# A change to a kernel

A Trainium2 kernel in raw Bass. Each change is traced through the code before it is run; then its result is given, and at the end why.

## The inputs

From the reference program:

~~~python
D_MODEL = 1024
BATCH = 1
SEQ = 256
DEPTH = 1
SB_WIDTH = D_MODEL // 2
SB_HEAD_DIM = 64
SB_HEADS = SB_WIDTH // SB_HEAD_DIM
SB_BLOCK = 128
HGRN_WIDTH = D_MODEL // 2
HGRN_HEAD_DIM = 128
HGRN_HEADS = HGRN_WIDTH // HGRN_HEAD_DIM
HGRN_CHUNK = 64
N_EXPERTS = 32
TOP_K = 4
D_FF = D_MODEL
SWIGLU_ALPHA = 1.702
SWIGLU_LIMIT = 7.0
EXPERT_BLOCK = 128
DEEPNORM_ALPHA = (2 * DEPTH) ** 0.25
DEEPNORM_BETA = (8 * DEPTH) ** -0.25
LN_EPS = 1e-5
RMS_EPS = 1e-6
IN_SPLITS = (SB_WIDTH, SB_WIDTH, SB_WIDTH, HGRN_WIDTH, HGRN_WIDTH, HGRN_WIDTH, HGRN_WIDTH, D_MODEL, D_MODEL)
IN_WIDTH = sum(IN_SPLITS)
D_CONV = D_MODEL
CONV_A_WIDTH = 3
EXPAND = 2
D_INNER = EXPAND * D_MODEL
HEAD_DIM = 64
N_HEADS = D_INNER // HEAD_DIM
N_GROUPS = 4
D_STATE = 128
SSD_CONV_WIDTH = 4
CHUNK = 128
D_XBC = D_INNER + 2 * N_GROUPS * D_STATE
D_FF_2 = 2816
FFN_CONV_WIDTH = 3
N_IN = 2 * D_MODEL + 3 * D_CONV + D_INNER + D_XBC + N_HEADS
EPS = 1e-5
DT_MIN = 1e-3
DT_MAX = 1e-1
def setup_inputs(seed=0):
    out = dict(first_inputs(seed))
    for name, value in second_inputs(seed + 1).items():
        if name != "x":
            out[name + "_2"] = value
    return out
def setup_inputs(seed=0):
    import zlib
    import numpy as np
    out = dict(_drawn_inputs(seed))
    spreads = {}
    factors = {'hgrn_lb_logits': 8.0,
     'hgrn_norm_g': 4.742,
     'router_b': 4.801,
     'expert_b_up': 8.0,
     'expert_b_down': 8.0,
     'ssd_conv_b_2': 4.252,
     'd_skip_2': 8.0,
     'ssd_norm_w_2': 5.812,
     'norm_ffn_w_2': 4.445,
     'ffn_conv_b_2': 6.36,
     'final_norm_w_2': 2.781}
    for name, (base, spread) in spreads.items():
        noise = np.random.default_rng([zlib.crc32(name.encode()), seed]).standard_normal(out[name].shape)
        drawn = base * np.exp(spread * noise) if base else spread * noise
        out[name] = __import__('jax').numpy.asarray(drawn.astype(out[name].dtype))
    for name, factor in factors.items():
        out[name] = (out[name] * factor).astype(out[name].dtype)
    return out
~~~

## The kernel

This version passes the check below. Parts that the changes do not touch are left out, as marked.

~~~python
from collections import namedtuple
from contextlib import ExitStack
import numpy as np
import concourse.bass as bass
from concourse import mybir
from concourse.alu_op_type import AluOpType as ALU
FP32 = mybir.dt.float32
F32R = mybir.dt.float32r
INT32 = mybir.dt.int32
ACT = mybir.ActivationFunctionType
LOG_EXP = "natural_log_exp_and_others"
AX = mybir.AxisListType
P = 128
T = 256
TT = T // P
D = 1024
KD = D // P
COLS = 256
RING = 3
SB_HEADS, SB_DIM = 8, 64
# ... lines 21 to 29 stand in the diff
LN_EPS, HG_EPS, RMS_EPS = 1e-5, 1e-6, 1e-5
NEG = -1.0e30
# ... lines 32 to 57 left out
        self.eng, self.sem, self.n = eng, sem, 0
# ... lines 59 to 62 left out
    def wait(self, n=None):
        self.eng.wait_ge(self.sem, self.n if n is None else n)
class Stream:
    def __init__(self, s, sem, name, w_hi, w_lo):
        self.s, self.w_hi, self.w_lo = s, w_hi, w_lo
        self.full = s.raw_full[name]
        self.hi_done = sem(f"{name}_hi_done")
        self.lo_done = sem(f"{name}_lo_done")
        self.gemm_done = sem(f"{name}_gemm_done")
    def load(self, sp, q, s, src, kt, cols):
        n = 3 * q + s
        if not (isinstance(q, int) and q == 0):
            sp.wait_ge(self.lo_done, n - 2)
        dst = self.s.raw[:, s, 0:kt * cols].rearrange("p (k n) -> p k n", k=kt)
        sp.dma_start(dst, src).then_inc(self.full[s], 16)
    def hi(self, act, q, s, size, gemms=None):
        act.wait_ge(self.full[s], 16 * (q + 1))
        if gemms is not None:
            act.wait_ge(self.gemm_done, gemms)
# ... lines 82 to 86 left out
    def w(self, s, kt, cols):
        return (self.w_hi[:, s, 0:kt * cols].rearrange("p (k n) -> p k n", k=kt),
                self.w_lo[:, s, 0:kt * cols].rearrange("p (k n) -> p k n", k=kt))
class FrontStream:
    SLOTS = RING + 1
    def __init__(self, s, sem, w_hi, spare, spare_low):
        self.full, self.w_hi = s.raw_full["m1"], w_hi
        self.slots = [s.raw[:, i, :] for i in range(RING)] + [spare[:, :]]
        self.low_slots = [s.raw_low[:, i, :] for i in range(RING)] + [spare_low[:, :]]
        self.hi_done, self.lo_done, self.gemm_done = sem("m1_hi_done"), sem("m1_lo_done"), sem("m1_gemm_done")
# ... lines 97 to 100 left out
    def load(self, sp, n, src, kt, cols, gemms=None):
        if gemms is not None:
            sp.wait_ge(self.gemm_done, gemms)
        dst = self.raw(n)[:, 0:kt * cols].rearrange("p (k n) -> p k n", k=kt)
        sp.dma_start(dst, src).then_inc(self.full[n % self.SLOTS], 16)
    def hi(self, act, n, gemms=None):
        act.wait_ge(self.full[n % self.SLOTS], 16 * (n // self.SLOTS + 1))
        if gemms is not None:
            act.wait_ge(self.gemm_done, gemms)
        act.activation(self.w_hi[:, n % RING, :], self.raw(n), ACT.Copy).then_inc(self.hi_done, 1)
    def lo(self, dve, n):
        dve.wait_ge(self.hi_done, n + 1)
        dve.tensor_tensor(self.low(n), self.raw(n), self.w_hi[:, n % RING, :].bitcast(FP32), ALU.subtract).then_inc(self.lo_done, 1)
    def w(self, n, kt, cols):
        return (self.w_hi[:, n % RING, 0:kt * cols].rearrange("p (k n) -> p k n", k=kt),
                self.low(n)[:, 0:kt * cols].rearrange("p (k n) -> p k n", k=kt))
def product3(pe, out, lhs, rhs, start, stop, shared=False):
    (ah, al), (bh, bl) = lhs, rhs
    pe.matmul(out, lhsT=ah, rhs=bh, start=start, stop=False, skip_group_check=shared)
    pe.matmul(out, lhsT=ah, rhs=bl, start=False, stop=False, skip_group_check=shared)
    return pe.matmul(out, lhsT=al, rhs=bh, start=False, stop=stop, skip_group_check=shared)
def features_out(pe, bank, w, x, j, kt, first=True, last=True, wait_k=None):
    shared = not (first and last)
    for t in range(2):
        for k in range(kt):
            c = slice((2 * j + t) * P, (2 * j + t + 1) * P)
            if wait_k and t == 0:
                wait_k(k)
# ... lines 129 to 144 stand in the diff
        if last and t == 0:
            m.then_inc(tile_done, 1)
    m.then_inc(unit_done, 1)
class LayerNorm:
    def __init__(self, dve, own, h, stats, mv, var_ready, rstd_ready, g, b, h_ready):
        self.dve, self.own, self.h, self.stats, self.mv = dve, own, h, stats, mv
        self.var_ready, self.rstd_ready, self.g, self.b, self.h_ready = var_ready, rstd_ready, g, b, h_ready
# ... lines 152 to 164 left out
    def scale(self, t):
        self.own.wait()
        self.dve.wait_ge(self.rstd_ready, t + 1)
        self.dve.scalar_tensor_tensor(out=self.h[:, t, :], in0=self.h[:, t, :], scalar=self.mv[:, t, 3:4], in1=self.b,
                                      op0=ALU.mult, op1=ALU.add).then_inc(self.h_ready, 1)
def inverse_root(act, own, dst, tmp, src, scale, bias, signal):
    own.add(act.activation(tmp, src, ACT.Ln, scale=scale, bias=bias))
    own.wait()
    act.activation(dst, tmp, ACT.Exp, scale=-0.5).then_inc(signal, 1)
def mixer1(nc, A, s, out_dbg=None):
    with ExitStack() as ctx:
# ... lines 176 to 178 left out
        def sem(name):
            sems.append(nc.alloc_semaphore(name))
            return sems[-1]
        sb_hi, sb_lo = sb("sb_hi", [P, 4, T], F32R), sb("sb_lo", [P, 4, T], F32R)
        hg_hi, hg_lo = sb("hg_hi", [P, 4, T], F32R), sb("hg_lo", [P, 4, T], F32R)
        x_hi, x_lo = sb("x_hi", [P, KD, T], F32R), sb("x_lo", [P, KD, T], F32R)
        w_hi = sb("m1_w_hi", [P, RING, KD * COLS], F32R)
        with nc.sbuf_tensor("m1_spare_low", [P, KD * COLS], F32R) as spare_low:
# ... lines 187 to 193 left out
        v_tok = in_place(early, 0, TT, 512)
        i_tok = in_place(early, 6656, TT, 512)
# ... lines 196 to 204 left out
        top, cnt = sb("top8", [P, TT, 8]), sb("route_cols", [P, 16])
        alpha_identity, gate_t = sb("alpha_identity", [P, P]), sb("gate_t", [N_EXPERTS, T])
# ... lines 207 to 226 left out
        st = FrontStream(s, sem, w_hi, spare, spare_low)
        evacuated = [sem(f"m1_evacuated{i}") for i in range(2)]
# ... lines 229 to 238 left out
            "f_ready", "lf_ready", "q_tanh", "e_args", "e_ready", "qk_ready", "lv_mm", "lv_tmp", "lv_add", "cross_out"))
        o_mm, o_copy, o_square, ms_mm, rstd_ready, o_gated, hg_hi_done, hg_done = (sem(n) for n in (
# ... lines 241 to 253 stand in the diff
        NB_UNITS, NO_UNITS = 4, 4
        bank_of_unit = list(range(NW)) + [NW + 2 * i for i in range(NB_UNITS)] + [NW + 8 + i for i in range(NO_UNITS)]
        gemms_after = [b + 1 for b in range(NW)] + [NW + 2 * i + 2 for i in range(NB_UNITS)] + [NW + 8 + i + 1 for i in range(NO_UNITS)]
        N_UNITS = NW + NB_UNITS + NO_UNITS
        HT_BANK, SPARE = (4, 5, 6, 7), 4
        def wait_bank(pe, b):
            if b >= 2:
                pe.wait_ge(evacuated[b % 2], b // 2)
        half_unit = lambda i: slice(i * KD * COLS // 2, (i + 1) * KD * COLS // 2)
        s.alpha_identity, s.gate_t, s.g_ready, s.first_h_ready = alpha_identity, gate_t, g_ready, h_ready
        def split_hi(act, n):
            if n < N_UNITS:
                st.hi(act, n, gemms_after[n - RING] if n >= RING else None)
# ... lines 267 to 269 left out
        def load_slot(sp, n, src, kt, cols):
            st.load(sp, n, src, kt, cols, gemms_after[n - st.SLOTS] if n >= st.SLOTS else None)
        def sync(sp):
            sp.dma_start(s.con[:, 0, :], A["constants"][:, 0:P]).then_inc(identity_loaded, 16)
            for t in range(TT):
# ... lines 275 to 286 stand in the diff
                        src = A[name]
# ... lines 288 to 297 left out
                    sp.dma_start(s.bias_rows[:, :], b_up).then_inc(bias_loaded, 16)
# ... lines 299 to 305 stand in the diff
                load_slot(sp, NW + u, w[:, :, 512 * c:512 * c + 512], 4, 512)
            def load_out(u):
                c, kh = u // 2, u % 2
                w = A["w_out"][0].rearrange("(k p) n -> p k n", p=P)
                load_slot(sp, NW + NB_UNITS + u, w[:, 4 * kh:4 * kh + 4, 512 * c:512 * c + 512], 4, 512)
# ... lines 311 to 323 left out
            sp.wait_ge(st.gemm_done, gemms_after[NW + NB_UNITS + 1])
            s.load_expert_unit(sp, 0, 0)
            sp.wait_ge(st.gemm_done, gemms_after[NW + NB_UNITS + 2])
            s.load_expert_unit(sp, 6, 1)
            sp.wait_ge(st.gemm_done, gemms_after[NW + NB_UNITS + 3])
            s.load_expert_unit(sp, 5, 0)
# ... lines 330 to 336 stand in the diff
            pool.memset(Q, 0.0).then_inc(levels_zero, 1)
# ... lines 338 to 344 left out
        def scalar(act):
            own = Count(act, act_own)
            for c in range(4):
                act.wait_ge(tr_done, c + 1)
                act.activation(x_hi[:, 2 * c:2 * c + 2, :].rearrange("p a t -> p (a t)"), s.bank[2 + c][:, :], ACT.Copy).then_inc(tr_hi, 1)
            act.wait_ge(st.full[0], 16)
# ... lines 351 to 354 left out
            def evac(n, dst, func, scale=1.0):
                act.wait_ge(st.gemm_done, gemms_after[n])
                act.activation(dst, s.bank[n % 2][:, :], func, scale=scale).then_inc(evacuated[n % 2], 1)
                split_hi(act, n + 3)
# ... lines 359 to 382 left out
            evac(0, pair(q_t, 0), ACT.Copy, SB_DIM ** -0.5)
            evac(1, pair(q_t, 1), ACT.Copy, SB_DIM ** -0.5)
            evac(2, pair(k_t, 0), ACT.Copy)
# ... lines 386 to 394 stand in the diff
            act.wait_ge(cols_ready, 2)
            act.activation(lb[:, 2:4, :], lb[:, 0:2, :], ACT.Exp).then_inc(cols_ready, 1)
            for c in range(2):
                evac(6 + c, pair(hk, c), ACT.Sigmoid)
# ... lines 399 to 402 left out
            for c in range(2):
                act.wait_ge(st.gemm_done, 9 + c)
# ... lines 405 to 412 stand in the diff
                j = n - 12
# ... lines 414 to 438 left out
            for c in range(4):
                act.wait_ge(hgr_out, c + 1)
                act.activation(pair(x_hi, c), pair(gates, c), ACT.Copy, scale=0.5).then_inc(merged_hi, 1)
# ... lines 442 to 453 left out
            for t in range(TT):
                act.wait_ge(top_ready, t + 1)
                act.activation(rt[:, t, 0, :], lg[:, t, :], ACT.Exp, bias=cnt[:, t:t + 1]).then_inc(ex_ready, 1)
        def vector(dve):
# ... lines 458 to 466 left out
            dve.tensor_scalar(alpha_identity[:, :], C("identity"), DEEPNORM_ALPHA, None, op0=ALU.mult).then_inc(alpha_ready, 1)
# ... lines 468 to 543 left out
            def exponent_args(j):
                if j == 0:
                    last = hb[:, :, P - 1:P].to_broadcast([P, 4, P])
# ... lines 547 to 559 left out
            for j in range(10):
# ... lines 561 to 582 left out
                if 2 <= j:
# ... lines 584 to 589 left out
                    for c in range(2):
# ... lines 591 to 598 left out
                        else:
                            dst = tmp[:, 512 * c:512 * c + 512].rearrange("p (b t) -> p b t", b=4)
# ... lines 601 to 651 left out
            def top_mask(t):
# ... lines 653 to 659 left out
                dve.tensor_scalar(cnt[:, t:t + 1], top[:, t, 0:1], -1.0, None, op0=ALU.mult).then_inc(top_ready, 1)
# ... lines 661 to 669 left out
                dve.scalar_tensor_tensor(out=mask, in0=rank, scalar=cnt[:, 4 + t:5 + t], in1=ge, op0=ALU.is_le, op1=ALU.mult).then_inc(mask_ready, 1)
            def first_slots(t):
# ... lines 672 to 675 left out
                dve.tensor_scalar(s.onehot[:, t, :], C("stack_iota")[:, SLOTS:P], s.slot[:, t, 0:1], None, op0=ALU.is_equal).then_inc(s.first_onehot, 1)
            dve.wait_ge(out_first, 2)
            centred_rows(0)
            dve.wait_ge(st.gemm_done, NW + 12)
# ... lines 680 to 702 left out
            step(dve.tensor_tensor(cnt[:, 15:16], cnt[:, 14:15], cnt[:, 13:14], ALU.add))
            own.wait()
            for t in range(TT):
                dve.tensor_scalar(s.gate[:, t, :], rt[:, t, 0, :], cnt[:, 8 + t:9 + t], None, op0=ALU.mult).then_inc(g_ready, 1)
# ... lines 707 to 713 stand in the diff
        def tensor(pe):
            pe.wait_ge(identity_loaded, 16)
# ... lines 716 to 720 left out
                    if t == 1 and k % 2:
                        m.then_inc(tr_done, 1)
# ... lines 723 to 734 stand in the diff
                for hh in range(4):
                    h = 4 * g + hh
                    r = slice(64 * (h % 2), 64 * (h % 2) + 64)
# ... lines 738 to 753 left out
            def pv(g):
# ... lines 755 to 757 left out
                pe.wait_ge(evacuated[0], 3)
                pe.wait_ge(evacuated[1], 3)
# ... lines 760 to 767 left out
            def first_gemm():
                hi, lo = st.w(0, KD, COLS)
# ... lines 770 to 782 left out
                m.then_inc(st.gemm_done, 1)
# ... lines 784 to 870 left out
            pe.wait_ge(alpha_ready, 1)
# ... lines 872 to 889 left out
            def keep_clock(n, bank):
                for i in range(n):
                    pe.matmul(s.bank[bank][:, 0:256], lhsT=C("identity"), rhs=s.con[:, 1:3, :].rearrange("p n c -> p (n c)"), start=True, stop=True)
# ... lines 893 to 906 left out
            keep_clock(1, 7)
            router(0)
# ... lines 909 to 926 stand in the diff
    DVE_STEPS = 5 + 2 * 2
    with ExitStack() as ctx:
# ... lines 929 to 931 left out
        def sem(name):
            sems.append(nc.alloc_semaphore(name))
            return sems[-1]
        sb("late_units_place", [P, PLACES - 4, KD * 512])
        bias_t = s.bias_t
        places, full, load = s.expert_places, s.expert_full, s.load_expert_unit
        up_rows = s.raw[:, 2, 0:1024].rearrange("p (b n) -> p b n", b=2)
        y_rows, g_rows = s.raw[:, 2, 1024:1536], s.raw[:, 2, 1536:2048]
        xg = sb("x_gathered", [P, KD, SLOTS])
        pre, tanh = sb("pre_act", [P, 2, 2, 2, 2 * SLOTS]), sb("tanhs", [P, 2, 2, 2 * SLOTS])
        onehot, scaled = s.onehot, sb("onehot_gated", [P, TT, 2, SLOTS])
        step_cols, bias_now = sb("step_cols", [P, 3, TT]), sb("bias_now", [P, 4, 4])
        sb("front_tail_left", [P, FRONT_TAIL[0] - 2326])
# ... lines 945 to 951 stand in the diff
        (unit_mm, first_mm, up_out, turned, bank_t_read, glu_ready, tanh_ready, act_ready, onehot_ready,
         gather_mm, gather_out, scatter_mm, scatter_out, y_out, scattered, bias_now_ready, dve_own) = (sem(n) for n in (
            "unit_mm", "first_mm", "up_out", "turned", "bank_t_read", "glu_ready", "tanh_ready", "act_ready", "onehot_ready",
            "gather_mm", "gather_out", "scatter_mm", "scatter_out", "y_out", "scattered", "bias_now_ready", "m2_dve_own"))
        ln_loaded, ln_own, act_own, var_ready, ln_rstd = (sem(n) for n in ("ln2_loaded", "ln_own", "m2_act_own", "m2_var_ready", "m2_ln_rstd"))
        rows_out, gather_turned, scaled_ready = sem("rows_out"), sem("gather_turned"), sem("scaled_ready")
        first_x_mm, first_x_out = sem("first_x_mm"), sem("first_x_out")
        gate_mm, gate_out = sem("gate_mm"), sem("gate_out")
        h_ready = s.h_ready
        C = lambda name: s.con[:, SHARED.index(name), :]
        iota = C("stack_iota")[:, SLOTS:P]
        ACC = 4
        U, TB = (s.bank[0], s.bank[1]), (s.bank[2], s.bank[3])
# ... lines 965 to 970 stand in the diff
            return eng.value_load(s.n_steps[0:1, 1:2], min_val=N_EXPERTS // ROUND, max_val=PASSES * N_EXPERTS // ROUND)
        def last_step(eng):
            return eng.value_load(s.n_steps[0:1, 3:4], min_val=N_EXPERTS - 1, max_val=PASSES * N_EXPERTS - 1)
        def last_round(eng):
            return eng.value_load(s.n_steps[0:1, 4:5], min_val=N_EXPERTS // ROUND - 1, max_val=PASSES * N_EXPERTS // ROUND - 1)
        def first_sync(sp):
            for j in range(PLACES, PLACES + ROUND * UNITS):
                sp.wait_ge(unit_mm, j - PLACES + 1)
                load(sp, j, j // UNITS)
        def sync(sp):
            n = n_steps(sp)
            rounds = n_rounds(sp)
# ... lines 983 to 997 stand in the diff
            sp.wait_ge(y_out, n)
# ... lines 999 to 1006 left out
        def act_rows_copy(act, i):
            act.wait_ge(gather_mm, i)
            act.activation(g_rows[:, :], TB[0][:, :], ACT.Copy).then_inc(rows_out, 1)
# ... lines 1010 to 1013 left out
        def act_step(act, i, last=False):
            act.wait_ge(first_mm, i + 1)
            act.activation(up_rows[:, 0, :], U[0][:, :], ACT.Copy).then_inc(up_out, 1)
            act.wait_ge(unit_mm, i * UNITS + 4)
# ... lines 1018 to 1027 left out
            act.activation(scatter[:, :], TB[1][:, 0:T], ACT.Copy).then_inc(scatter_out, 1)
            if not last:
                act_gather_copy(act, i + 1)
            act.wait_ge(unit_mm, i * UNITS + 6)
            act.activation(y_rows[:, :], U[0][:, :], ACT.Copy, scale=0.5).then_inc(y_out, 1)
# ... lines 1033 to 1039 stand in the diff
        def scalar(act):
            own = Count(act, act_own)
            last = last_step(act)
            with act.Fori(ROUND, last) as i:
# ... lines 1044 to 1050 left out
        def vector_steps(dve, steps):
# ... lines 1052 to 1058 left out
            def one_hots(i, base, last):
# ... lines 1060 to 1067 left out
                dve.wait_ge(dve_own, base + (2 if last else 3))
# ... lines 1069 to 1076 left out
            def step(i, last=False):
                base = i * DVE_STEPS
                one_hots(i, base, last)
                dve.wait_ge(bias_now_ready, i + 1)
                for b in range(2):
                    both = pre[:, b, :, :, :]
                    dve.wait_ge(turned, i * 2 + b + 1)
                    dve.tensor_tensor(both.rearrange("p g k n -> p (g k) n").rearrange("p a (h n) -> p a h n", h=2),
                                      TB[b][:, :].rearrange("p (a h n) -> p a h n", a=4, h=2),
                                      bias_now[:, :, 2 * b:2 * b + 2].unsqueeze(3).to_broadcast([P, 4, 2, SLOTS]), ALU.add).then_inc(bank_t_read, 1)
                    dve.wait_ge(bank_t_read, i * 2 + b + 1)
                    glu, lin = pre[:, b, :, 0, :], pre[:, b, :, 1, :]
                    dve.tensor_scalar(glu, glu, 7.0, None, op0=ALU.min).then_inc(glu_ready, 1)
                    dve.tensor_scalar(lin, lin, 7.0, -7.0, op0=ALU.min, op1=ALU.max).then_inc(dve_own, 1)
                for b in range(2):
                    glu, lin = pre[:, b, :, 0, :], pre[:, b, :, 1, :]
                    g = tanh[:, b, :, :]
                    dve.wait_ge(tanh_ready, i * 2 + b + 1)
                    dve.scalar_tensor_tensor(out=g, in0=g, scalar=1.0, in1=glu, op0=ALU.add, op1=ALU.mult).then_inc(dve_own, 1)
                    dve.wait_ge(dve_own, base + (3 if last else 5) + 2 + b + 1)
                    dve.scalar_tensor_tensor(out=act_t[:, b, :, :, :].rearrange("p g h n -> p g (h n)"), in0=lin, scalar=1.0, in1=g,
                                             op0=ALU.add, op1=ALU.mult).then_inc(act_ready, 1)
                if not last:
                    bias_copy(i + 1).then_inc(bias_now_ready, 1)
# ... lines 1101 to 1125 left out
        def tensor_steps(pe, first):
            def first_gather(part):
                k0, k1 = FIRST_PARTS[part]
# ... lines 1129 to 1135 stand in the diff
                pe.wait_ge(onehot_ready, i)
                for t in range(TT):
                    for c in range(2):
                        m = pe.matmul(TB[0][rows[c], :], lhsT=onehot[:, t, :], rhs=s.h[:, t, 512 * c:512 * c + 512], start=(t == 0), stop=(t == 1))
                m.then_inc(gather_mm, 1)
            def turn_gather(i):
                pe.wait_ge(rows_out, i)
                for q in range(4):
                    first = 256 * (q // 2) + q % 2
                    m = pe.transpose(TB[0][:, P * q:P * q + P], g_rows[:, first:256 * (q // 2) + 256:2], C("identity"))
                m.then_inc(gather_turned, 1)
            def turn_scatter():
                for t in range(TT):
                    m = pe.transpose(TB[1][:, P * t:P * t + P], scaled[:, t, :, :].rearrange("p a n -> p (a n)"), C("identity"))
                m.then_inc(scatter_mm, 1)
            def scatter_rows(t):
                for c in range(2):
# ... lines 1153 to 1163 stand in the diff
                for a in range(2):
                    for half in range(2):
                        c = 2 * b + half
                        m = pe.matmul(U[b][rows[half], :], lhsT=xg[:, 2 * u + a, :], rhs=w[:, a, 512 * c:512 * c + 512],
# ... lines 1168 to 1173 left out
            def down_part(j, p, b):
                w = places[p].rearrange("p (c g n) -> p c g n", c=2, g=2)
                for half in range(2):
                    for g in range(2):
                        for c in range(2):
# ... lines 1179 to 1188 stand in the diff
                    m = pe.transpose(U[1][0:N_EXPERTS, P * t:P * t + P], s.gate[:, t, :], C("identity"))
                m.then_inc(gate_mm, 1)
            def output_bias():
                for t in range(TT):
# ... lines 1193 to 1223 stand in the diff
                turn(0)
                pe.wait_ge(up_out, i * 2 + 2)
                turn(1)
                pe.wait_ge(bank_t_read, i * 2 + 1)
# ... lines 1228 to 1234 stand in the diff
                if known and r == GATE_STEP:
                    turn_gates()
# ... lines 1237 to 1239 left out
                pe.wait_ge(bank_t_read, i * 2 + 2)
                turn_scatter()
# ... lines 1242 to 1248 stand in the diff
                pe.wait_ge(s.first_onehot, 2)
                pe.wait_ge(s.first_h_ready, 2)
# ... lines 1251 to 1254 left out
            else:
                n = n_steps(pe)
                last = last_round(pe)
                with pe.Fori(1, last) as q:
# ... lines 1259 to 1265 stand in the diff
                    scatter_rows(t).then_inc(scattered, 1)
        def first_tensor(pe):
# ... lines 1268 to 1271 left out
def mixer2(nc, A, s):
    XBC_TAPS, A_TAPS, N_HEADS, N_GROUPS = 4, 3, 32, 4
    with ExitStack() as ctx:
# ... lines 1275 to 1277 left out
        def sem(name):
            sems.append(nc.alloc_semaphore(name))
            return sems[-1]
# ... lines 1281 to 1284 left out
        with nc.sbuf_tensor("w_dt_hi", [P, KD, N_HEADS], F32R) as w_dt_hi, nc.sbuf_tensor("w_dt_lo", [P, KD, N_HEADS], F32R) as w_dt_lo:
# ... lines 1286 to 1306 left out
        st = s.back
# ... lines 1308 to 1320 left out
        merged, merged_hi, merged_done, out_first, h_done = (sem("m3_" + n) for n in (
# ... lines 1322 to 1339 left out
        def split_hi(act, n):
            st.hi(act, n // 3, n % 3, KD * COLS, n - 2 if n >= 3 else None)
# ... lines 1342 to 1350 left out
        def sync(sp):
            w_in = A["w_in_2"][0].rearrange("(k p) n -> p k n", p=P)
# ... lines 1353 to 1390 left out
        def scalar(act):
# ... lines 1392 to 1417 left out
            def evac(n, dst, func, scale=1.0, signal=None):
                act.wait_ge(st.gemm_done, n + 1)
                act.activation(dst, s.bank[bank_of[n]][:, :], func, scale=scale).then_inc(signal or evac_sem[bank_of[n]], 1)
# ... lines 1421 to 1461 left out
            def group_hi(g):
# ... lines 1463 to 1465 left out
                dst = ya_hi if g < 2 else u_hi
# ... lines 1467 to 1507 left out
        def vector(dve):
# ... lines 1509 to 1568 left out
            def masked_cb(g):
                dve.wait_ge(cb_mm, g + 1)
                dve.wait_ge(cb_mm, 4)
                src, dst = s.bank[3 + g], cbm[:, g, :]
# ... lines 1573 to 1770 left out
def ffn(nc, A, s):
# ... lines 1772 to 1775 left out
    with ExitStack() as ctx:
# ... lines 1777 to 1779 left out
        def sem(name):
            sems.append(nc.alloc_semaphore(name))
            return sems[-1]
# ... lines 1783 to 1790 left out
        st, BASE = s.back, 56
# ... lines 1792 to 1803 left out
        def split_hi(act, n):
            if n < N_UNITS:
                st.hi(act, (BASE + n) // 3, (BASE + n) % 3, size(n), BASE + n - 2)
# ... lines 1807 to 1811 left out
        def half(x, t, c):
# ... lines 1813 to 1969 left out
def whole_block(nc, A, out):
    with ExitStack() as ctx:
# ... lines 1972 to 1974 left out
        s.bank = [ctx.enter_context(nc.psum_tensor(f"bank{i}", [P, 512], FP32)) for i in range(8)]
        with nc.sbuf_tensor("raw_low_parts", [P, RING, KD * COLS], F32R) as s.raw_low:
# ... lines 1977 to 1986 left out
        s.n_steps = sb("n_steps", [1, 5], INT32)
# ... lines 1988 to 1997 left out
        s.raw_full = {name: [nc.alloc_semaphore(f"{name}_raw_full{i}") for i in range(n)] for name, n in (("m1", FrontStream.SLOTS), ("back", RING))}
        s.expert_full = [nc.alloc_semaphore(f"expert_place{p}_full") for p in range(PLACES + len(EXTRA))]
        def load_expert_unit(sp, j, e, p=None):
            p = j % PLACES if p is None else p
            u, place, full = j % EXPERT_UNITS, s.expert_places[p], s.expert_full[p]
            if u < 4:
                w = A["expert_w_up"][0].rearrange("e (u p a) n -> e u p (a n)", p=P, a=2)[bass.ds(e, 1), u, :, :]
                sp.dma_start(place, w.rearrange("o p n -> (o p) n")).then_inc(full, 16)
            else:
                w = A["expert_w_down"][0].rearrange("e (c p g) n -> e p c (g n)", p=P, g=2)[bass.ds(e, 1), :, 2 * (u - 4):2 * (u - 4) + 2, :]
                sp.dma_start(place.rearrange("p (c n) -> p c n", c=2), w.rearrange("o p c n -> (o p) c n")).then_inc(full, 16)
        s.load_expert_unit = load_expert_unit
        def load_first(sp, i):
            c0 = 2 * D + COLS * i
# ... lines 2012 to 2017 stand in the diff
                nc.sbuf_tensor("b_down", [N_EXPERTS, D], FP32) as s.b_down, \
                nc.sbuf_tensor("onehot", [P, TT, SLOTS], FP32) as s.onehot:
            s.expert_places = [s.raw[:, 0:2, :].rearrange("p a n -> p (a n)")] + [s.expert_weights[:, u, :] for u in range(3)]
            with nc.sbuf_tensor("expert_weights_late", [P, PLACES - 4, KD * 512], FP32) as late, \
                    nc.sbuf_tensor("front_tail_place", [P, FRONT_TAIL[0]], FP32), \
                    nc.sbuf_tensor("expert_weights_extra", [P, KD * 512], FP32) as extra, \
                    nc.sbuf_tensor("front_end_place", [P, FRONT_TAIL[1]], FP32), \
                    nc.sbuf_tensor("expert_weights_top", [P, KD * 512], FP32) as top, \
                    nc.sbuf_tensor("expert_weights_highest", [P, KD * 512], FP32) as highest:
# ... lines 2027 to 2029 left out
            s.h_ready = nc.alloc_semaphore("m2_h_ready")
# ... lines 2031 to 2101 left out
~~~

## The check

Each version is built for the chip and then run in the instruction-level simulator with its race detector on. The run must end, and the outputs must be finite and agree with the reference within bounds. A version can fail by a data race, a semaphore race, a deadlock, NaN or inf, wrong values, a read of memory that it has not written, or a refusal by the build. The simulator fills memory that was never written with NaN and refuses most reads of bytes that still belong to an earlier tile. The race detector takes semaphore waits and drains, with what follows from them, as order. Queue order serves between TensorE's matmuls and transposes, except in the row-tile case below; on another engine it does not order a compute instruction's write after an earlier compute instruction's read, whatever the distance. It also counts as data races, when nothing orders them, two engines on one PSUM bank and 32-partition quadrant, reads included; two matmuls from different row tiles of one tiling mode into one bank and quadrant; and two Pool instructions in which different Q7 cores both read or both write the same 16 partitions, the cores being counted from each operand's start partition. A wait on an engine's compute instruction covers its earlier compute instructions. Most reads of SBUF or PSUM bytes last written under another tensor's name are refused, padding included.

## Change 1, to the kernel above

~~~diff
--- before.py
+++ after.py
@@ -21,9 +21,9 @@
 HG_HEADS, HG_DIM = 4, 128
 N_EXPERTS, TOP_K, SLOTS = 32, 4, 64
 EXPERT_UNITS, PLACES, ROUND = 6, 8, 4
-EXTRA = {18: PLACES + 1, 19: PLACES, 20: PLACES + 2}
-EXTRA_AT = {EXTRA[20]: 8, EXTRA[18]: 15}
-LAST = N_EXPERTS - 1
+EXTRA = {0: PLACES + 1, 1: PLACES, 2: PLACES + 2}
+EXTRA_AT = {EXTRA[2]: 8, EXTRA[0]: 15}
+EXTRA_EXPERT = N_EXPERTS - ROUND
 FRONT_TAIL = (2436, 1260)
 PASSES = T // SLOTS
 DEEPNORM_ALPHA = 2.0 ** 0.25
@@ -129,16 +129,11 @@
             m = product3(pe, bank[:, t * T:(t + 1) * T], (w[0][:, k, c], w[1][:, k, c]),
                          (x[0][:, k, :], x[1][:, k, :]), first and k == 0 and (t == 0 or not shared), last and k == kt - 1, shared)
     return m
-def tokens_out(pe, bank, w, x, kt, x_of):
-    for t in range(TT):
-        for k in range(kt):
-            c = slice(t * P, (t + 1) * P)
-            m = product3(pe, bank[:, t * COLS:(t + 1) * COLS], (x_of(0, k)[:, c], x_of(1, k)[:, c]),
-                         (w[0][:, k, :], w[1][:, k, :]), k == 0, k == kt - 1)
-    return m
-def rows_out(pe, banks, w, kt, x_of, first, last, tile_done, unit_done, shared=False):
+def rows_out(pe, banks, w, kt, x_of, first, last, tile_done, unit_done, shared=False, wait_tile=None):
     for t in range(TT):
         c = slice(t * P, (t + 1) * P)
+        if wait_tile:
+            wait_tile(t)
         for k in range(kt):
             m = product3(pe, banks[t][:, :], (x_of(0, k)[:, c], x_of(1, k)[:, c]), (w[0][:, k, :], w[1][:, k, :]),
                          first and k == 0, last and k == kt - 1, shared)
@@ -241,13 +236,14 @@
             "o_mm", "o_copy", "o_square", "ms_mm", "rstd_ready", "o_gated", "hg_hi_done", "hg_done"))
         sbr_out, hgr_out, merged_hi, merged_done = (sem(n) for n in ("sbr_out", "hgr_out", "merged_hi", "merged_done"))
         bias_loaded, bias_mm, bias_ready = sem("bias_loaded"), sem("bias_mm"), sem("bias_ready")
-        out_first, alpha_ready = sem("out_first"), sem("alpha_ready")
+        out_first, alpha_ready, token_first = sem("out_first"), sem("alpha_ready"), sem("token_first")
         rb_mm, rb_ready, centred = sem("rb_mm"), sem("rb_ready"), sem("centred")
         var_ready, ln_rstd, h_ready, ht_mm, ht_out, lg_mm = (sem(n) for n in (
             "var_ready", "ln_rstd", "h_ready", "ht_mm", "ht_out", "lg_mm"))
         top_ready, ex_ready, mask_ready, pos_mm, g_ready = (sem(n) for n in (
             "top_ready", "ex_ready", "mask_ready", "pos_mm", "g_ready"))
         SEG = {"sq": 0, "sk": 512, "sv": 1024, "hq": 1536, "hf": 2048, "hi": 2560, "hg": 3072, "gate": 3584}
+        TOKEN_MAJOR = ("sv", "hi")
         order = [(n, c) for n in ("sq", "sk", "sv", "hf", "hq", "hi", "hg") for c in (0, 1)]
         order += [("gate", c) for c in range(8)]
         NW = len(order)
@@ -275,12 +271,15 @@
                 sp.dma_start(s.h[:, t, :], A["x"][0, t * P:t * P + P, :]).then_inc(x_loaded[t], 16)
             w_in = A["w_in"][0].rearrange("(k p) n -> p k n", p=P)
             for n, (seg, c) in enumerate(order):
-                c0 = SEG[seg] + COLS * c
-                load_slot(sp, n, w_in[:, :, c0:c0 + COLS], KD, COLS)
+                if seg in TOKEN_MAJOR:
+                    load_slot(sp, n, w_in[:, 4 * c:4 * c + 4, SEG[seg]:SEG[seg] + 512], 4, 512)
+                else:
+                    c0 = SEG[seg] + COLS * c
+                    load_slot(sp, n, w_in[:, :, c0:c0 + COLS], KD, COLS)
                 if n == RING - 1:
                     rest = A["constants"][:, P:len(SHARED) * P].rearrange("p (n c) -> p n c", c=P)
                     sp.dma_start(s.con[:, 1:len(SHARED), :], rest).then_inc(con_loaded, 16)
-                if n == RING:
+                if n == RING + 1:
                     sp.dma_start(con1[:, :, :], A["constants"][:, len(SHARED) * P:].rearrange("p (n c) -> p n c", c=P)).then_inc(con1_loaded, 16)
                     sp.wait_ge(rows_zero, 1)
                     for name, (tile, r, rows) in s.row_map.items():
@@ -299,7 +298,7 @@
                     sp.dma_start(s.b_down[:, :], A["expert_b_down"][0]).then_inc(bias_loaded, 16)
                 for j, p in EXTRA.items():
                     if p in EXTRA_AT and n == EXTRA_AT[p]:
-                        s.load_expert_unit(sp, j, LAST, p)
+                        s.load_expert_unit(sp, j, EXTRA_EXPERT, p)
             branch_w = [(name, c) for name in ("w_branch_sb", "w_branch_hgrn") for c in range(2)]
             for u, (name, c) in enumerate(branch_w):
                 w = A[name][0].rearrange("(k p) n -> p k n", p=P)
@@ -330,7 +329,7 @@
             s.load_expert_unit(sp, 7, 1)
             sp.wait_ge(h_ready, 2)
             sp.wait_ge(lg_mm, 2)
-            s.load_expert_unit(sp, 19, LAST, EXTRA[19])
+            s.load_expert_unit(sp, 1, EXTRA_EXPERT, EXTRA[1])
         def gpsimd(pool):
             pool.memset(s.rows[:, :, :], 0.0).then_inc(rows_zero, 1)
             pool.wait_ge(z_mm, 8)
@@ -386,9 +385,17 @@
             evac(3, pair(k_t, 1), ACT.Copy)
             z_copy(0)
             softplus_parts(0)
-            tok = lambda t, c: t[:, :, COLS * c:COLS * c + COLS]
-            for c in range(2):
-                evac(4 + c, tok(v_tok, c), ACT.Copy)
+            def evac_tokens(n, use, dst):
+                act.wait_ge(st.gemm_done, gemms_after[n])
+                split_hi(act, n + 3)
+                for t in range(TT):
+                    if t == 0:
+                        act.wait_ge(token_first, use)
+                    else:
+                        act.wait_ge(st.gemm_done, gemms_after[n + 1])
+                    act.activation(dst[:, t, :], s.bank[t][:, :], ACT.Copy).then_inc(evacuated[t], 1)
+                split_hi(act, n + 4)
+            evac_tokens(4, 1, v_tok)
             act.wait_ge(tr_done, 4 + 3)
             act.activation(s.cols[:, 0:3, :].rearrange("p a t -> p (a t)"), s.bank[6][:, 0:384], ACT.Copy).then_inc(cols_ready, 1)
             weights(0)
@@ -405,8 +412,7 @@
                 act.activation(pair(hq, c), s.bank[c][:, :], ACT.Tanh, scale=0.5).then_inc(q_tanh, 1)
                 split_hi(act, 11 + c)
             weights(1)
-            for c in range(2):
-                evac(10 + c, tok(i_tok, c), ACT.Copy)
+            evac_tokens(10, 2, i_tok)
             sb_out(0)
             sb_out(1)
             for n in range(12, NW):
@@ -707,7 +713,7 @@
             step(dve.tensor_scalar(s.n_steps[0:1, 0:1], cnt[0:1, 15:16], float(N_EXPERTS), None, op0=ALU.add))
             step(dve.tensor_scalar(s.n_steps[0:1, 3:4], cnt[0:1, 15:16], float(N_EXPERTS - 1), None, op0=ALU.add))
             step(dve.tensor_scalar(s.n_steps[0:1, 4:5], cnt[0:1, 15:16], float(N_EXPERTS - ROUND), 1.0 / ROUND, op0=ALU.add, op1=ALU.mult))
-            step(dve.tensor_scalar(s.n_steps[0:1, 2:3], cnt[0:1, 15:16], float(N_EXPERTS - ROUND), float(EXPERT_UNITS), op0=ALU.add, op1=ALU.mult))
+            step(dve.tensor_scalar(s.n_steps[0:1, 2:3], cnt[0:1, 15:16], float(N_EXPERTS - 2 * ROUND), float(EXPERT_UNITS), op0=ALU.add, op1=ALU.mult))
             step(dve.tensor_scalar(s.n_steps[0:1, 1:2], cnt[0:1, 15:16], float(N_EXPERTS), 1.0 / ROUND, op0=ALU.add, op1=ALU.mult))
             dve.wait_ge(g_ready, 2)
             own.wait()
@@ -723,12 +729,14 @@
             def gemm(n):
                 st_w = st.w(n, KD, COLS)
                 pe.wait_ge(st.lo_done, n + 1)
-                wait_bank(pe, n)
-                if order[n][0] in ("sv", "hi"):
-                    m = tokens_out(pe, s.bank[n % 2], st_w, None, KD, lambda part, k: (x_hi, x_lo)[part][:, k, :])
+                seg, half = order[n]
+                if seg in TOKEN_MAJOR:
+                    rows_out(pe, s.bank[0:2], st.w(n, 4, 512), 4, lambda part, k: (x_hi, x_lo)[part][:, 4 * half + k, :],
+                             half == 0, half == 1, token_first, st.gemm_done,
+                             wait_tile=(lambda t: wait_bank(pe, n + t)) if half == 0 else None)
                 else:
-                    m = features_out(pe, s.bank[n % 2], st_w, (x_hi, x_lo), 0, KD)
-                m.then_inc(st.gemm_done, 1)
+                    wait_bank(pe, n)
+                    features_out(pe, s.bank[n % 2], st_w, (x_hi, x_lo), 0, KD).then_inc(st.gemm_done, 1)
             def z_products(g):
                 pe.wait_ge(evacuated[0], 2)
                 pe.wait_ge(evacuated[1], 2)
@@ -909,18 +917,19 @@
             turned_rows(1)
             keep_clock(1, SPARE)
             router(1)
-            keep_clock(2, SPARE)
+            pe.wait_ge(h_ready, 1)
+            s.residual_row(pe, 0, 0)
             m0, m1 = rt[:, 0, 1, :], rt[:, 1, 1, :]
             pe.wait_ge(mask_ready, 1)
             pe.matmul(s.bank[0][:, 64:64 + N_EXPERTS], lhsT=C("strict_upper"), rhs=m0, start=True, stop=True).then_inc(pos_mm, 1)
             pe.matmul(s.bank[3][:, 0:N_EXPERTS], lhsT=C("ones"), rhs=m0, start=True, stop=False)
-            keep_clock(2, SPARE)
+            s.residual_row(pe, 0, 1)
             pe.wait_ge(mask_ready, 2)
             pe.matmul(s.bank[1][:, 64:64 + N_EXPERTS], lhsT=C("ones"), rhs=m0, start=True, stop=False)
             pe.matmul(s.bank[1][:, 64:64 + N_EXPERTS], lhsT=C("strict_upper"), rhs=m1, start=False, stop=True).then_inc(pos_mm, 1)
             pe.matmul(s.bank[3][:, 0:N_EXPERTS], lhsT=C("ones"), rhs=m1, start=False, stop=True).then_inc(pos_mm, 1)
-            keep_clock(2, SPARE)
             pe.wait_ge(h_ready, 2)
+            s.residual_row(pe, 1, 0)
         return Programs(sync, gpsimd, scalar, vector, tensor), sems
 def experts(nc, A, s):
     UNITS = EXPERT_UNITS
@@ -945,7 +954,7 @@
         sb("extra_unit_place", [P, KD * 512])
         act_t = sb("activations", [P, 2, 2, 2, SLOTS])
         scatter = sb("scatter", [P, T])
-        top = places[EXTRA[18]]
+        top = places[EXTRA[0]]
         ln_gb = top[:, 0:2 * D].rearrange("p (a d) -> p a d", a=2)
         stats = top[:, 2 * D:2 * D + 24].rearrange("p (t c s) -> p t c s", t=TT, c=2)
         mv = top[:, 2 * D + 24:2 * D + 32].rearrange("p (t c) -> p t c", t=TT)
@@ -965,6 +974,7 @@
         rows = (slice(0, SLOTS), slice(SLOTS, P))
         GATE_STEP = 1
         FIRST_PARTS = ((0, 2), (2, 4), (4, KD))
+        first_banks = (s.bank[2], s.bank[7], s.bank[3])
         def n_steps(eng):
             return eng.value_load(s.n_steps[0:1, 0:1], min_val=N_EXPERTS, max_val=PASSES * N_EXPERTS)
         def n_rounds(eng):
@@ -983,15 +993,14 @@
             def reload(q, j):
                 sp.wait_ge(unit_mm, q * (ROUND * UNITS) + (ROUND * UNITS + j + 1))
                 load(sp, PLACES + j, (q * ROUND + (ROUND + (PLACES + j) // UNITS)) % N_EXPERTS)
-            with sp.Fori(0, rounds - 2) as q:
+            with sp.Fori(0, rounds - 3) as q:
                 for j in range(ROUND * UNITS):
                     reload(q, j)
-            released = sp.value_load(s.n_steps[0:1, 2:3], min_val=(N_EXPERTS - ROUND) * UNITS, max_val=(PASSES * N_EXPERTS - ROUND) * UNITS)
-            for j in range(PLACES, ROUND * UNITS):
-                if j not in EXTRA:
+            released = sp.value_load(s.n_steps[0:1, 2:3], min_val=(N_EXPERTS - 2 * ROUND) * UNITS, max_val=(PASSES * N_EXPERTS - 2 * ROUND) * UNITS)
+            for j in range(PLACES, 2 * ROUND * UNITS):
+                if j - ROUND * UNITS not in EXTRA:
                     sp.wait_ge(unit_mm, released + (j - PLACES + 1))
-                    load(sp, j, N_EXPERTS - ROUND + j // UNITS)
-            sp.wait_ge(unit_mm, released + 19)
+                    load(sp, j, N_EXPERTS - 2 * ROUND + j // UNITS)
             sp.dma_start(ln_gb[:, 0, :], A["ln2_g"][0].partition_broadcast(P)).then_inc(ln_loaded, 16)
             sp.dma_start(ln_gb[:, 1, :], A["ln2_b"][0].partition_broadcast(P)).then_inc(ln_loaded, 16)
             s.load_step_widths(sp)
@@ -1033,7 +1042,7 @@
         def first_scalar(act):
             for part, (k0, k1) in enumerate(FIRST_PARTS):
                 act.wait_ge(first_x_mm, part + 1)
-                act.activation(xg[:, k0:k1, :], s.bank[5 + part][:, 0:SLOTS * (k1 - k0)].rearrange("p (k n) -> p k n", n=SLOTS),
+                act.activation(xg[:, k0:k1, :], first_banks[part][:, 0:SLOTS * (k1 - k0)].rearrange("p (k n) -> p k n", n=SLOTS),
                                ACT.Copy).then_inc(first_x_out, 1)
             for i in range(ROUND):
                 act_step(act, i)
@@ -1129,7 +1138,7 @@
                 for k in range(k0, k1):
                     f = 256 * (k // 2) + k % 2
                     for t in range(TT):
-                        m = pe.matmul(s.bank[5 + part][:, SLOTS * (k - k0):SLOTS * (k - k0) + SLOTS], lhsT=s.h[:, t, f:256 * (k // 2) + 256:2],
+                        m = pe.matmul(first_banks[part][:, SLOTS * (k - k0):SLOTS * (k - k0) + SLOTS], lhsT=s.h[:, t, f:256 * (k // 2) + 256:2],
                                       rhs=onehot[:, t, :], start=(t == 0), stop=(t == 1))
                 m.then_inc(first_x_mm, 1)
             def gather(i):
@@ -1153,11 +1162,12 @@
                     m = pe.matmul(s.bank[ACC + 2 * t + c][:, :], lhsT=scatter[rows[c], P * t:P * t + P], rhs=y_rows[rows[c], :],
                                   start=False, stop=True, skip_group_check=True)
                 return m
-            def unit_loaded(q, j, p):
+            def unit_loaded(q, j, p, final):
                 if p >= PLACES:
                     pe.wait_ge(full[p], 16)
                 else:
-                    pe.wait_ge(full[p], (q * (ROUND * UNITS // PLACES) + (j // PLACES + 1)) * 16)
+                    left_out = 1 if final and p in EXTRA else 0
+                    pe.wait_ge(full[p], (q * (ROUND * UNITS // PLACES) + (j // PLACES + 1 - left_out)) * 16)
             def up_part(j, p, b, first, last):
                 u = j % UNITS
                 w = places[p].rearrange("p (a n) -> p a n", a=2)
@@ -1179,10 +1189,6 @@
                             m = pe.matmul(U[0][rows[c], :], lhsT=act_t[:, b, g, half, :], rhs=w[:, half, g, 512 * c:512 * c + 512],
                                           start=(b + half + g == 0), stop=(b + half + g == 3))
                 m.then_inc(unit_mm, 1)
-            def residual_rows():
-                for t in range(TT):
-                    for c in range(2):
-                        pe.matmul(s.bank[ACC + 2 * t + c][:, :], lhsT=s.alpha_identity[:, :], rhs=s.h[:, t, 512 * c:512 * c + 512], start=True, stop=True)
             def turn_gates():
                 pe.wait_ge(s.g_ready, 2)
                 for t in range(TT):
@@ -1193,31 +1199,32 @@
                     for c in range(2):
                         pe.matmul(s.bank[ACC + 2 * t + c][:, :], lhsT=s.gate_t[:, P * t:P * t + P], rhs=s.b_down[:, 512 * c:512 * c + 512],
                                   start=False, stop=True, skip_group_check=True)
-            def step(q, r, last=False):
+            def step(q, r, last=False, final=False):
                 known = isinstance(q, int) and q == 0
                 i = q * ROUND + r
                 j = UNITS * r
-                place = [EXTRA[j + u] if last and j + u in EXTRA else (j + u) % PLACES for u in range(UNITS)]
+                place = [EXTRA[j + u] if final and j + u in EXTRA else (j + u) % PLACES for u in range(UNITS)]
                 if known and r == 0:
                     pe.wait_ge(first_x_out, 1)
                 else:
                     pe.wait_ge(gather_out, i)
                 if known and r == GATE_STEP + 1:
                     pe.wait_ge(gate_out, 1)
-                unit_loaded(q, j, place[0])
+                unit_loaded(q, j, place[0], final)
                 up_part(j, place[0], 1, True, False)
                 pe.wait_ge(y_out, i + 1)
                 up_part(j, place[0], 0, True, False).then_inc(unit_mm, 1)
                 if known and r == 0:
+                    pe.wait_ge(s.g_ready, 1)
                     first_gather(2)
                     pe.wait_ge(first_x_out, 2)
                 for u in range(1, 3):
                     if known and r == 0 and u == 2:
                         pe.wait_ge(first_x_out, 3)
-                    unit_loaded(q, j + u, place[u])
+                    unit_loaded(q, j + u, place[u], final)
                     up_part(j + u, place[u], 0, False, False)
                     up_part(j + u, place[u], 1, False, False).then_inc(unit_mm, 1)
-                unit_loaded(q, j + 3, place[3])
+                unit_loaded(q, j + 3, place[3], final)
                 up_part(j + 3, place[3], 0, False, True).then_inc(first_mm, 1)
                 up_part(j + 3, place[3], 1, False, True).then_inc(unit_mm, 1)
                 pe.wait_ge(up_out, i * 2 + 1)
@@ -1228,7 +1235,7 @@
                 if not last:
                     gather(i + 1)
                 if known and r == 0:
-                    residual_rows()
+                    s.residual_row(pe, 1, 1)
                 else:
                     for t in range(TT):
                         scatter_rows(t)
@@ -1242,7 +1249,7 @@
                 if not last:
                     turn_gather(i + 1)
                 for b in range(2):
-                    unit_loaded(q, j + 4 + b, place[4 + b])
+                    unit_loaded(q, j + 4 + b, place[4 + b], final)
                     pe.wait_ge(act_ready, i * 2 + b + 1)
                     down_part(j + 4 + b, place[4 + b], b)
             if first:
@@ -1259,7 +1266,7 @@
                     for r in range(ROUND):
                         step(q, r)
                 for r in range(ROUND):
-                    step(last, r, r == ROUND - 1)
+                    step(last, r, r == ROUND - 1, True)
                 pe.wait_ge(y_out, n + 1)
                 pe.wait_ge(scatter_out, n)
                 for t in range(TT):
@@ -2012,6 +2019,9 @@
             w = A["w_in_2"][0].rearrange("(k p) n -> p k n", p=P)[:, :, c0:c0 + COLS]
             sp.dma_start(s.raw[:, i, :].rearrange("p (k n) -> p k n", k=KD), w).then_inc(s.raw_full["back"][i], 16)
         s.load_first = load_first
+        def residual_row(pe, t, c):
+            pe.matmul(s.bank[4 + 2 * t + c][:, :], lhsT=s.alpha_identity[:, :], rhs=s.h[:, t, 512 * c:512 * c + 512], start=True, stop=True)
+        s.residual_row = residual_row
         with nc.sbuf_tensor("expert_weights", [P, 3, KD * 512], FP32) as s.expert_weights, \
                 nc.sbuf_tensor("bias_rows", [P, 512], FP32) as s.bias_rows, \
                 nc.sbuf_tensor("bias_t", [P, N_EXPERTS, 4, 4], FP32) as s.bias_t, \
~~~

### Trace

1. Diff in order.
- EXTRA keys 18/19/20 become 0/1/2, still places 9/8/10, and the expert becomes 28.
- `tokens_out` goes; `rows_out` gains `wait_tile`.
- Semaphore `token_first` is new.
- "sv" and "hi" load as k-halves of 512 columns; the con1 and row loads move from n==3 to n==4.
- `evac_tokens` and `gemm` use banks 0 and 1, `evacuated` and `gemm_done`.
- `n_steps[2]` becomes (c+24)*6.
- Three `keep_clock` calls give way to `residual_row` on banks 4, 5, 6.
- LN2 `top` is place 9.
- `first_banks` is (2, 7, 3).
- The reload loop has rounds-3 trips and a tail of 8..47; the wait on released+19 goes.
- `unit_loaded` gets `left_out`, `step` gets `final`, and a `g_ready` wait is added.

2. Operand shapes of the token GEMM. Unit 4 loads `w_in[:, 0:4, 1024:1536]` and unit 5 loads `4:8`. Each is 4*512 = 2048 elements, the whole slot of KD*COLS. `st.w(n, 4, 512)` gives [P,512] moving operands, and `x_hi[:, 4*half+k, :][:, c]` gives 128 stationary columns. The output is one full fp32 bank, 512 columns, which the Trainium skill's PSUM page allows for one matmul. The k indices of x and w agree: 0..3, then 4..7.

3. Accumulation. Half 0 has first=True, so start comes at k=0 on bank 0 and then on bank 1, with no stop. Half 1 has start False and stop at k=3. The two tiles are in different banks, so neither start clears the other's bits. No printed line writes bank 0 or 1 between units 4 and 5; the PE order at 784-870 is left out.

4. Semaphore counts for units 4 and 5. `wait_bank(pe, 4)` needs evacuated[0]>=2 (evac 0 and 2), and `wait_bank(pe, 5)` needs evacuated[1]>=2 (evac 1 and 3). gemm_done becomes 5 after half 0 and 6 after half 1. token_first becomes 1 at tile 0 of half 1. ACT reads bank 0 after token_first>=1 and bank 1 after gemm_done>=6, then brings both `evacuated` to 3. gemm(6) waits evacuated[0]>=3, gemm(7) waits evacuated[1]>=3, and `pv` waits for both at 3. For units 10 and 11 the waits are 5 and 5, as before, and both counts end at 6. token_first reaches 2 at the second use.

5. Does the split order starve PE? evac(2) splits 5, evac(3) splits 6, `evac_tokens(4)` splits 7 then 8, evac(6) splits 9, evac(7) splits 10, the hq pair splits 11 and 12, and `evac_tokens(10)` splits 13 and 14. evac(12) splits 15. Nothing is missed or repeated. hi(7) overwrites w_hi slot 1 after gemm 4 (gemm_done 5), and hi(8) overwrites slot 2 after gemm_done 6. gemm(5) needs only hi(5), long issued, so ACT waiting on token_first does not block it.

6. Consumers of v_tok and i_tok. ACT used to write column halves and now writes token halves. A consumer waiting on `evacuated[0]` alone would break. `pv` waits for both; the reader of i_tok is left out.

7. con1 at n==4. `load_slot(4)` first waits gemm_done>=1. Would gemm 0 need con1 or the rows? Printed, PE starts from the identity and the x transposes, and ACT's wait on `tr_done, 4 + 3` stands after unit 5. The vector lines 458-466 are left out. Nothing printed makes a cycle.

8. Expert loads. `first_sync` loads global units 8..31. `reload` q=0, j=0 loads unit 32 after unit_mm>=25, so unit 24 is done. With R rounds the last trip is q=R-4, j=23, unit 24(R-2)+7. The tail starts at 24(R-2)+8, with no gap. For R=8, released = 24*6 = 144 = 24(R-2), equal to min_val. Tail j=8 waits 145, so unit 144 is done; place 0 is free. j=24,25,26 are skipped (j-24 in EXTRA). j=27 is expert 24+4=28, place 3, unit type 3. j=32 is place 0 after 144+25. j=47 is expert 31 after 144+40.

9. PE's final counts. At r=0 places are 9, 8, 10, each waiting for 16. Unit 3 is place 3: (7*3+1)*16. Local unit 8 on place 0 waits for (7*3+1+1-1)*16 = 22 loads. Loads into place 0 before the final round are 21, and unit 8's is the 22nd. Local unit 16 waits for 23. Is `p in EXTRA` comparing a place with unit keys? The keys 0, 1, 2 equal the skipped places 0, 1, 2, so it is right. Places 3..7 are unchanged. First steps keep final False.

10. LN2 loads into place 9. Its last reader is final unit 0, complete at released+25, and the last tail wait is released+40. So the removed +19 wait is no longer needed. The last step now reads places 2..7, where 18..20 used to be extra. Printed loads after that go to place 9; `load_first` would write raw, whose place 0 was last read by unit 16 in step n-2, covered by `y_out, n`. Lines 999-1006 and `load_step_widths` are left out.

11. Residual rows. `residual_row(pe,0,0)` writes bank 4, (0,1) bank 5, (1,0) bank 6, after h_ready>=1 and h_ready>=2 respectively. The last `keep_clock` on bank 4 precedes router(1), and the three later ones are gone, so nothing printed restarts these banks. `h_ready` 1 is now awaited before pos_mm: does DVE scale h before it waits for pos_mm? Lines 680-702 are left out. The HT banks feed the router, whose own inputs come from their evacuation, so the readers should be past before router(1) ends.

12. New gather banks. Part 0 is bank 2, and its next writer in TB[0] follows first_x_out>=1. Part 1 is bank 7, overwritten by `s.residual_row(pe, 1, 1)` after first_x_out>=2. Part 2 is bank 3, where DVE reads expert counts: cnt[15] is computed before `own.wait()` and the gates, so `pe.wait_ge(s.g_ready, 1)` covers that read. g_ready needs pos_mm and mask work that PE has already issued. Bank 3 as TB[1] follows first_x_out>=3. ACT reads the same `first_banks`. Part 2 uses 256 columns and parts 0 and 1 use 128. `mask_ready` is awaited before the gathers, so an earlier DVE read of bank 2 would be past.

13. Accumulators. Residual starts set the bits in banks 4..7, bank 7 last, in step 0 and before the first scatter at step 1. Scatter and bias rows use start=False and therefore add.

14. Weighing. The counts of loads, units, banks and splits all agree. The remaining risks sit in unseen lines: h_ready against pos_mm in DVE order, con1 behind gemm 0, and a single-semaphore wait for i_tok. The riskiest printed access is the part 2 gather into bank 3, closed by `pe.wait_ge(s.g_ready, 1)`. The forecast is a pass.

Verdict before the run: it passes the check (chance of passing: 82 in 100).

### Result

The version passed the check. It also gave the right result on a Trainium2 chip.

## Why change 1 passed

A near version failed with a data race:

~~~text
PsumBankConflict: PSUM bank conflict (core 0): Activation READ(bank2) and the earlier PE WRITE(bank2) both use PSUM bank 2, partitions 0-31, and nothing orders them: the earlier instruction is PE instruction #1473 and engine Activation is only synchronized with PE instructions through #1469.
Prior Instruction I-2749 :  PE Matmult out=[dt.float32@bank2_set+192:[[512, 128], [1, 64]]] in=[dt.float32@onehot_set+64:[[128, 128], [1, 64]], dt.float32@hidden_set+1281:[[2048, 128], [2, 128]]] start_tensor_calc=False stop_tensor_calc=True tile_size=(128, 128) tile_position=(0, 0)  update:S[first_x_mm]++1
[cut]
~~~

From that version to this one:

~~~diff
--- before.py
+++ after.py
@@ -975,4 +975,5 @@
         GATE_STEP = 1
         FIRST_PARTS = ((0, 2), (2, 4), (4, KD))
+        first_banks = (s.bank[2], s.bank[7], s.bank[3])
         def n_steps(eng):
             return eng.value_load(s.n_steps[0:1, 0:1], min_val=N_EXPERTS, max_val=PASSES * N_EXPERTS)
@@ -1042,5 +1043,5 @@
             for part, (k0, k1) in enumerate(FIRST_PARTS):
                 act.wait_ge(first_x_mm, part + 1)
-                act.activation(xg[:, k0:k1, :], TB[0][:, SLOTS * k0:SLOTS * k1].rearrange("p (k n) -> p k n", n=SLOTS),
+                act.activation(xg[:, k0:k1, :], first_banks[part][:, 0:SLOTS * (k1 - k0)].rearrange("p (k n) -> p k n", n=SLOTS),
                                ACT.Copy).then_inc(first_x_out, 1)
             for i in range(ROUND):
@@ -1138,5 +1139,5 @@
                     f = 256 * (k // 2) + k % 2
                     for t in range(TT):
-                        m = pe.matmul(TB[0][:, SLOTS * k:SLOTS * k + SLOTS], lhsT=s.h[:, t, f:256 * (k // 2) + 256:2],
+                        m = pe.matmul(first_banks[part][:, SLOTS * (k - k0):SLOTS * (k - k0) + SLOTS], lhsT=s.h[:, t, f:256 * (k // 2) + 256:2],
                                       rhs=onehot[:, t, :], start=(t == 0), stop=(t == 1))
                 m.then_inc(first_x_mm, 1)
@@ -1215,4 +1216,5 @@
                 up_part(j, place[0], 0, True, False).then_inc(unit_mm, 1)
                 if known and r == 0:
+                    pe.wait_ge(s.g_ready, 1)
                     first_gather(2)
                     pe.wait_ge(first_x_out, 2)
~~~

The easiest place to break is `first_gather`: PE runs ahead with the next part while Activation copies the last. `first_banks = (s.bank[2], s.bank[7], s.bank[3])` keeps each copy off the bank PE is filling. The near version put all parts in `TB[0]`, bank 2, at different columns. Its message names PE #1473, writing at `bank2_set+192`: that is k=3, the end of part 1, four matmuls after #1469. Activation had synchronized only through #1469, so its read is likely the part 0 copy, after `first_x_mm` 1. Disjoint columns do not help: the message and the skill's PSUM page both count bank and 32-partition quadrant.

The move needs its own order. Bank 7 is restarted by `s.residual_row(pe, 1, 1)` only after `pe.wait_ge(first_x_out, 2)`. Bank 3 held the `C("ones")` count products; `pe.wait_ge(s.g_ready, 1)` stands before `first_gather(2)`, and `g_ready` follows `cnt[:, 15:16]` and `own.wait()`. The DVE read of bank 3 is left out, so that protection is likely. Leaving out that wait alone is not run.

The trace in hindsight. The forecast was right. Step 12 decided it: it walks banks 2, 7 and 3 with their later writers, but never states the danger the banks remove, an Activation copy beside PE's next part in one bank. Step 5 is false in "gemm(5) needs only hi(5)": `gemm` waits `pe.wait_ge(st.lo_done, n + 1)`, so lo_done>=6. Steps 3, 6, 7, 10 and 11 left points to unprinted lines; step 12's DVE read of bank 3 and its claim on the DVE read of bank 2 rest on such lines too. The pass settles these for the simulator: h_ready before pos_mm makes no deadlock, con1 at n==4 is harmless, and the i_tok reader is ordered.

To carry over. When a gather is split into parts that one engine writes while another copies the earlier part, check that neighbouring parts lie in different PSUM banks, and that each newly borrowed bank's earlier reader is waited for.
